# A change to a kernel

A Trainium2 kernel in raw Bass. Each change is traced through the code before it is run; then its result is given, and at the end why.

## The inputs

From the reference program:

~~~python
D_MODEL = 1024
BATCH = 1
SEQ = 256
DEPTH = 2
GRID_W = 64
CTX_LEN = 256
EPS = 1e-6
ROPE_BASE = 10000.0
ATTN_BLOCK = 128
A_HEADS = 4
A_DK = 128
A_DV = 128
A_WIDTH = A_HEADS * A_DK
HGRN_CHUNK = 16
B_HEADS = 4
B_HALF = 64
B_DV = 2 * B_HALF
B_WIDTH = B_HEADS * B_DV
EVEN_IN = 5 * A_WIDTH + 3 * B_WIDTH
C_HEADS = 16
C_KV_HEADS = 4
C_HEAD_DIM = 64
C_WINDOW = 128
ODD_IN = (C_HEADS + 2 * C_KV_HEADS) * C_HEAD_DIM
N_EXPERTS = 16
N_GROUPS = 4
EXPERTS_PER_GROUP = N_EXPERTS // N_GROUPS
TOP_K = 2
D_EXPERT = 1024
MOE_BLOCK = 128
N_EVEN = (DEPTH + 1) // 2
N_ODD = DEPTH // 2
F32 = jnp.float32
DEPTH_2 = 1
F_GROUP_W = 128
F_WIDTH = D_MODEL // 2
F_GROUPS = F_WIDTH // F_GROUP_W
D_INNER = (3 * D_MODEL) // 2
SSD_HEAD_DIM = 64
SSD_HEADS = D_INNER // SSD_HEAD_DIM
SSD_GROUPS = 4
D_STATE = 128
CONV_W = 3
CHUNK = 128
CONV_CH = D_INNER + 2 * SSD_GROUPS * D_STATE
N_BRANCH = 2
P_IN = F_WIDTH + D_INNER + CONV_CH + 2 * SSD_HEADS + N_BRANCH * D_MODEL
EC_FACTOR = 2
def setup_inputs(seed=0):
    out = dict(first_inputs(seed))
    for name, value in second_inputs(seed + 1).items():
        if name != "x":
            out[name + "_2"] = value
    return out
def setup_inputs(seed=0):
    import zlib
    import numpy as np
    out = dict(_drawn_inputs(seed))
    spreads = {}
    factors = {'hgrn_lb_logits': 3.872,
     'hgrn_onorm_g': 3.215,
     'swa_sink': 8.0,
     'norm_ffn_post_2': 4.029,
     'd_skip_2': 2.953}
    for name, (base, spread) in spreads.items():
        noise = np.random.default_rng([zlib.crc32(name.encode()), seed]).standard_normal(out[name].shape)
        drawn = base * np.exp(spread * noise) if base else spread * noise
        out[name] = __import__('jax').numpy.asarray(drawn.astype(out[name].dtype))
    for name, factor in factors.items():
        out[name] = (out[name] * factor).astype(out[name].dtype)
    return out
~~~

## The kernel

This version passes the check below. Parts that the changes do not touch are left out, as marked.

~~~python
import math
import numpy as np
import concourse.bass as bass
from concourse import mybir
P = 128
D = 1024
NS = 5
SLOT = 8 * 512
F32 = mybir.dt.float32
U32 = mybir.dt.uint32
I32 = mybir.dt.int32
F32R = mybir.dt.float32r
ALU = mybir.AluOpType
ACT = mybir.ActivationFunctionType
AX = mybir.AxisListType
# ... lines 16 to 18 left out
C_ID, C_LE, C_LT, C_GE, C_COS, C_SIN, C_ROT, C_NF, C_NB = 0, 128, 256, 384, 512, 768, 1024, 1152, 1280
# ... lines 20 to 76 left out
        self.sem, self.base, self.step = sem, base, step
# ... lines 78 to 82 left out
    def new(self, name, by, step=1):
        idle = self.idle.setdefault(by, [])
        if idle:
            sem, base = idle.pop(0)
        else:
            self.made += 1
            sem, base = self.nc.alloc_semaphore(f"{name}_{self.made}"), 0
        sig = Sig(sem, base, step)
        sig.by = by
        return sig
    def retire(self, total, *sigs):
        for s in sigs:
            self.idle[s.by].append((s.sem, s.base + s.step * total))
class Steps:
    def __init__(self, eng, sem):
        self.eng, self.sem, self.n = eng, sem, 0
    def add(self, ins):
        ins.then_inc(self.sem, 1)
        self.n += 1
    @property
    def now(self):
        return self.sem, self.n
    def settle(self, ins):
        self.add(ins)
        self.eng.wait_ge(self.sem, self.n)
# ... lines 108 to 110 left out
        self.slot, self.use, self.prev, self.order, self.count = [], [], [], [], {"pe": 0, "dve": 0}
    def add(self, key, src, by, k=8, width=512):
        self.at[key] = len(self.rows)
        self.rows.append((src, by, k, width))
        self.order.append(self.count[by])
        self.count[by] += 1
# ... lines 117 to 135 left out
def program(nc, I, out):
    pe, dve, act, pool, sp = nc.tensor, nc.vector, nc.scalar, nc.gpsimd, nc.sync
    S = Signals(nc)
    vs = Steps(dve, nc.alloc_semaphore("vector_step"))
# ... lines 140 to 161 left out
    X = fixed("X", 4 * D).rearrange("p (c d) -> p c d", c=4)
    MOD = fixed("MOD", D, parts=12)
    KC = fixed("KC", C_KEEP + 3)[:, 0:C_KEEP]
# ... lines 165 to 174 left out
    ident = KC[:, C_ID:C_ID + P]
    PS = nc.alloc_psum_tensor("PS", [P, 4096], F32)[:, :]
    def bank(i, n=1):
        return PS[:, i * 512:(i + n) * 512]
    def room(name, words, at, dt=F32, parts=P):
        assert at + words <= ROOM, (name, at + words)
        return tile(name, words, A0 + at, dt, parts)
    def chunked(a, c):
        return a.rearrange("p (c n) -> p c n", c=c)
# ... lines 184 to 192 left out
    def mm(o, l, r, start, stop, **kw):
        return pe.matmul(o, l, r, start=start, stop=stop, **kw)
    W = Pieces()
# ... lines 196 to 268 left out
        s, (_, _, k, width) = W.slot[n], W.rows[n]
# ... lines 270 to 292 left out
    def sync_pieces(start, end):
        for n in range(start, end):
            src, by, k, width = W.rows[n]
# ... lines 296 to 300 left out
            dst, _ = piece(next_key[n])
            sp.dma_start(dst, src).then_inc(landed(n)[0], 16)
    next_key = {n: key for key, n in W.at.items()}
    class Cut:
# ... lines 305 to 322 left out
        def vector(self, i):
            if i >= self.n:
                return
            w, _ = self.weights(i)
# ... lines 327 to 361 left out
    def two(a):
        return a.rearrange("p (c t) -> p c t", c=2)
    def of_chunk(parts, c):
        return tuple((lambda k, a=a: a[:, k, c * P:(c + 1) * P]) for a in parts)
    def normed(chunks, shift, scale, H, HT, rs, squares, there=()):
        n = len(chunks)
        groups = [r for r in range(2) if any(c // 2 == r for c in chunks)]
        squared, rooted, odd = S.new("squared", "act"), S.new("rooted", "act"), S.new("odd_turned", "act")
        meant, made, even = S.new("meant", "dve"), S.new("made", "dve"), S.new("even_turned", "dve")
        spread, turned = S.new("spread", "pe"), S.new("turned", "pe")
# ... lines 372 to 435 left out
    def small(n):
        small_top[0] += n
        return column(small_top[0] - n, n)
# ... lines 439 to 445 left out
    MODS = []
    for tag, half, bias, gains, dst, js in (
            ("ada0", 0, I["ada_b"][0], ((2, I["norm_mix_g"][0]), (8, I["norm_ffn_g"][0])), None, range(2)),
            ("ada0", 0, I["ada_b"][0], ((2, I["norm_mix_g"][0]), (8, I["norm_ffn_g"][0])), M0, range(2, 6)),
            ("ada1", 0, I["ada_b"][1], ((2, I["norm_mix_g"][1]), (8, I["norm_ffn_g"][1])), M1, range(6)),
            ("ada2", 1, I["b_mod_2"][0], ((2, I["norm_mix_pre_2"][0]), (4, I["norm_mix_post_2"][0]),
                                          (8, I["norm_ffn_pre_2"][0]), (10, I["norm_ffn_post_2"][0])), M2, range(6))):
# ... lines 453 to 465 left out
    def mod_gpsimd(u):
        _, _, bias, gains, _, _, h = MODS[u]
        _, GB, br = mod_tiles(u)
# ... lines 469 to 479 left out
    def mod_tensor(u):
        tag, half, _, _, _, js, h = MODS[u]
        sums, _, br = mod_tiles(u)
# ... lines 483 to 500 left out
    def mod_vector(u):
        tag, _, _, _, dst, js, h = MODS[u]
        sums, GB, _ = mod_tiles(u)
        for _ in js:
# ... lines 505 to 512 left out
    def mod_scalar(u):
        _, _, _, _, dst, js, h = MODS[u]
        _, GB, _ = mod_tiles(u)
        for _ in js:
# ... lines 517 to 521 left out
        for _ in g:
# ... lines 523 to 710 left out
    def level_tiles(d, c):
        _, _, ee, kk, qq, _, _, _ = hgrn_tiles[d]
# ... lines 713 to 737 left out
            ins.then_inc(R["summed"].sem, 1)
# ... lines 739 to 805 left out
    def hgrn_scalar(d):
# ... lines 807 to 809 left out
        for step, c in enumerate(chunk_order(d)):
            es, _ = level_tiles(d, c)
# ... lines 812 to 824 left out
                    ins.then_inc(R["exped"].sem, 1)
# ... lines 826 to 838 left out
    def hgrn_tensor(d):
        kt_, cum, ee, kk, qq, A_, tA, Sf = hgrn_tiles[d]
        S_, R = h4(Sf), recur[d]
        for step, c in enumerate(chunk_order(d)):
            Qf = Q[:, c, :, :].rearrange("p h t -> p (h t)")
            _, ws = level_tiles(d, c)
# ... lines 845 to 861 left out
                    last.then_inc(R["scored"].sem, 1)
# ... lines 863 to 951 left out
    rope_t = room("rope", 256, 9216)
# ... lines 953 to 959 left out
    gate_used, lam_summed, raw = S.new("gate_used", "dve"), S.new("lambda_summed", "dve"), S.new("raw_taken", "dve")
    roped, rope_made = S.new("roped", "dve"), S.new("rope_made", "pe")
    cutB = Cut(in_units[1], 16, cut_bufs)
    NZ = XROWS // P
# ... lines 964 to 992 left out
    def project_b_vector():
        def rope(dst, i, b):
# ... lines 995 to 1037 left out
    def project_b_tensor():
        def rope(src, i, b):
# ... lines 1040 to 1068 left out
    YC = chunked(room("YC", 2048, 2048), 4)
    Pm = [[room("weights", 512, 12032 + 2048 * m + 512 * i) for i in range(4)] for m in range(2)]
    aT = [room("weights_T", 512, 16128 + 512 * i) for i in range(2)]
    small_top[0] = 392
    sts = [small(8) for _ in range(4)]
    ss = small(16)
    scored, maxed = S.new("scored", "pe"), S.new("maxed", "dve")
    exped, mixed = S.new("exped", "act"), S.new("mixed", "dve")
    turned, valued = S.new("turned", "pe"), S.new("valued", "pe")
    even_taken, odd_taken, y_taken = S.new("even_taken", "dve"), S.new("odd_taken", "act"), S.new("y_taken", "dve")
# ... lines 1079 to 1081 left out
    def staggered(n, *stages):
        for i in range(n + len(stages) - 1):
            for k, stage in enumerate(stages):
                if stage and 0 <= i - k < n:
                    stage(i - k)
    def diff_tensor():
        def scores(u):
            qi, h = divmod(u, 4)
            k0, nk = keys_of(qi)
            if u > 1:
                pe.wait_ge(*exped(u - 2))
            for m in range(2):
                pr = slice(64 * m, 64 * m + 64)
                mm(bank(2 * (u % 2) + m)[:, 0:nk], QA[pr, h, qi * P:(qi + 1) * P], KA[pr, h, k0:k0 + nk],
                   True, True).then_inc(scored.sem, 1)
        def turn(u):
# ... lines 1098 to 1100 left out
            if u > 1:
                pe.wait_ge(*(even_taken, odd_taken)[u % 2](u // 2 - 1))
            for j in range(nk // P):
                last = pe.transpose(b[:, j * P:(j + 1) * P], Pm[0][u % 4][:, j * P:(j + 1) * P], ident)
            last.then_inc(turned.sem, 1)
        def values(u):
            qi, h = divmod(u, 4)
            k0, nk = keys_of(qi)
            pe.wait_ge(*(even_taken, odd_taken)[u % 2](u // 2))
            if h == 0 and qi > 1:
                pe.wait_ge(*y_taken(qi - 2))
# ... lines 1112 to 1114 left out
            last.then_inc(valued.sem, 1)
        staggered(16, scores, None, None, turn, values)
    def diff_scalar():
        def exps(u):
            nk, st = keys_of(u // 4)[1], sts[u % 4]
            act.wait_ge(*maxed(u))
            for m in range(2):
                ins = act.activation(Pm[m][u % 4][:, 0:nk], bank(2 * (u % 2) + m)[:, 0:nk], ACT.Exp,
                                     bias=st[:, m:m + 1], scale=0.125, accum_out=st[:, 2 + m:3 + m])
            ins.then_inc(exped.sem, 1)
        def take(u):
            nk = keys_of(u // 4)[1]
            if u % 2:
                act.wait_ge(*turned(u))
                if u > 1:
                    act.wait_ge(*valued(u - 2))
                act.copy(aT[1][:, 0:nk], bank(5)[:, 0:nk]).then_inc(odd_taken.sem, 1)
# ... lines 1132 to 1134 left out
    def diff_vector():
        def maxima(u):
            nk, st = keys_of(u // 4)[1], sts[u % 4]
            if u > 3:
                dve.wait_ge(*turned(u - 4))
            for m in range(2):
                dve.wait_ge(*scored(2 * u + m))
                vs.add(dve.tensor_reduce(st[:, m:m + 1], bank(2 * (u % 2) + m)[:, 0:nk], AX.X, ALU.max))
            dve.wait_ge(*vs.now)
            dve.tensor_scalar(st[:, 0:2], st[:, 0:2], -0.125, None, ALU.mult).then_inc(maxed.sem, 1)
        def mix(u):
            nk, st = keys_of(u // 4)[1], sts[u % 4]
            a0, a1 = (Pm[m][u % 4][:, 0:nk] for m in range(2))
            dve.wait_ge(*exped(u))
# ... lines 1149 to 1152 left out
        def take(u):
            nk = keys_of(u // 4)[1]
            if u % 2 == 0:
                dve.wait_ge(*turned(u))
                if u > 1:
                    dve.wait_ge(*valued(u - 2))
                dve.tensor_copy(aT[0][:, 0:nk], bank(4)[:, 0:nk]).then_inc(even_taken.sem, 1)
        def keep(u):
            if u % 4 == 3:
                dve.wait_ge(*valued(u))
                dve.tensor_copy(YB[:, u // 4, :], bank(6 + u // 4 % 2)).then_inc(y_taken.sem, 1)
        dve.wait_ge(*sub_in(0))
        staggered(16, maxima, None, mix, take, keep)
        dve.wait_ge(*y_taken(3))
        for c in allc:
            vs.add(dve.tensor_tensor(Pm[0][c], YB[:, c, :], YB[:, c, :], ALU.mult))
        dve.wait_ge(*vs.now)
        for c in allc:
            vs.add(dve.tensor_reduce(ss[:, 4 * c:4 * c + 4], h4(Pm[0][c]), AX.X, ALU.add))
        dve.wait_ge(*vs.now)
# ... lines 1173 to 1196 left out
    added, gained = S.new("added", "dve"), S.new("gained", "dve")
    x_squared = S.new("x_squared", "act")
# ... lines 1199 to 1217 left out
    def wo_scalar():
        for t in range(8):
            c, j = t // 2, 4 * (t % 2)
            act.wait_ge(*y_turned(t))
            act.copy(YP_[0][:, j:j + 4, c * P:(c + 1) * P], chunked(bank(t), 4)).then_inc(y_high.sem, 1)
        for i in range(8):
            cutW.scalar(i)
        for c in allc:
            act.wait_ge(*gained(4 + c))
            if c:
                act.wait_ge(*x_squared(c - 1))
            act.activation(SQ, X[:, c, :], ACT.Square, accum_out=XS[:, c:c + 1]).then_inc(x_squared.sem, 1)
    def wo_vector():
# ... lines 1231 to 1241 left out
        for h in range(2):
# ... lines 1243 to 1247 left out
            for c in allc:
                k = 4 * h + c
                if k > 1:
                    dve.wait_ge(*gained(k - 2))
                dve.tensor_tensor(branch[c % 2], bank(k), gate_rows[c // 2][:, sl], ALU.mult).then_inc(added.sem, 1)
                dve.wait_ge(*added(k))
                dve.tensor_tensor(X[:, c, sl], X[:, c, sl], branch[c % 2], ALU.add).then_inc(gained.sem, 1)
# ... lines 1255 to 1264 left out
    def routed(layer, chunks, BL, zeroed, resume):
# ... lines 1266 to 1411 left out
        class Blocks:
# ... lines 1413 to 1442 left out
            def unit(self, i):
                m, j = divmod(i, 24)
                w, there, _ = self[m, "gud"[j // 8], j // 4 % 2]
# ... lines 1446 to 1456 left out
        def wide_turn_tensor(B, t, src):
# ... lines 1458 to 1461 left out
            last.then_inc(B.turned.sem, 1)
        def wide_turn_scalar(B, t, dst, j):
            act.wait_ge(*B.turned(t))
            act.copy(dst[0][:, j:j + 4, :], chunked(bank(6 + t % 2), 4)).then_inc(B.high.sem, 1)
# ... lines 1466 to 1516 left out
        def wide_out_scalar(B, m):
# ... lines 1518 to 1520 left out
            act.copy(yo[m % 2][:, 512:1024], bank(5)).then_inc(B.y[1].sem, 1)
# ... lines 1522 to 1616 left out
        def narrow_in_tensor(B, m):
# ... lines 1618 to 1620 left out
            for i in range(8):
                last = pe.transpose(bank(4)[:, i * 64:(i + 1) * 64], xe[m % 2][0:64, i * P:(i + 1) * P], ident[0:64, 0:64])
            last.then_inc(B.x_turned.sem, 1)
        def narrow_in_scalar(B, m):
            act.wait_ge(*B.x_turned(m))
            act.copy(xeT[m % 2], chunked(bank(4), 8)).then_inc(B.x_taken.sem, 1)
        def narrow_pair(B, m, mt, T, b):
            for part in range(2):
                w, there, _ = B[m, mt, part]
# ... lines 1630 to 1635 left out
        def narrow_tensor(B, m):
# ... lines 1637 to 1649 left out
            for j in range(4):
                last = pe.transpose(bank(5)[:, j * P:(j + 1) * P], hid[i][:, j * P:(j + 1) * P], ident)
# ... lines 1652 to 1681 left out
        def fetch(m):
            if m > 1:
                pool.wait_ge(*(B.turned(B.turn_of(m - 2, "x") + 1) if wide else B.x_turned(m - 2)))
# ... lines 1685 to 1721 left out
        def more_sync(m):
            expert = nc.sync.value_load(OE[0:1, m:m + 1], min_val=0, max_val=15)
            if m > 1:
                sp.wait_ge(*(B2.turned(B2.turn_of(m - 2, "x") + 1) if wide else B2.x_turned(m - 2)))
# ... lines 1726 to 1773 left out
        if wide:
            S.retire(64, B.turned, B.high, B.low)
# ... lines 1776 to 1778 left out
        R = [room("row", D, D * i) for i in range(2 * nch)]
        fg = room("final_g", D, 8192)
# ... lines 1781 to 1785 left out
        gained, x_squared = S.new("gained", "dve"), S.new("x_squared", "act")
        def combine_gpsimd():
# ... lines 1788 to 1794 left out
            if layer:
                pool.dma_start(fg, to_all(I["final_norm_g"], D)).then_inc(fg_in.sem, 16)
            pool.wait_ge(*gate_spread(len(groups) - 1))
            pool.dma_start(MOD, (M1, M2)[layer]).then_inc(mod_in2.sem, 16)
        def combine_tensor():
            for r in groups:
                for h in range(2):
                    last = mm(bank(2 * r + h), ident[0:12, 10 + r:11 + r].to_broadcast([12, P]),
                              MOD[:, h * 512:h * 512 + 512], True, True)
                last.then_inc(gate_spread.sem, 1)
        def combine_scalar():
            for i in range(nch):
                act.wait_ge(*row_in[i](1))
                act.mul(R[2 * i + 1], R[2 * i + 1], wk[1][:, i:i + 1]).then_inc(scaled.sem, 1)
            for i, c in enumerate(chunks):
                act.wait_ge(*gained(i))
                if i:
                    act.wait_ge(*x_squared(i - 1))
                act.activation(SQ, X[:, c, :], ACT.Square, accum_out=XS[:, c:c + 1]).then_inc(x_squared.sem, 1)
        def combine_vector():
            for i, c in enumerate(chunks):
# ... lines 1816 to 1820 left out
                dve.tensor_tensor(X[:, c, :], X[:, c, :], a, ALU.add).then_inc(gained.sem, 1)
# ... lines 1822 to 1824 left out
        combine_vector()
        sp.wait_ge(*row_in[0 if layer else nch - 1](1))
        sync_pieces(*resume)
        for eng in (pe, act, dve):
            meet(eng)
        S.retire(2, *row_in)
        S.retire(len(groups), gate_spread)
        S.retire(nch, scaled, gained, x_squared)
        return mod_in2(0), fg_in(0) if layer else None, fg
    mod_there, _, _ = routed(0, allc, P, xp_zero(2 * NZ - 17), (end0, end0 + 10))
    HT = chunked(room("HT", 8 * 512, 0), 8)
    H = chunked(room("H", 4 * D, 4096), 4)
# ... lines 1837 to 1851 stand in the diff
    norm1 = normed(allc, 0, 2, H, HT, XS, None, there=(mod_there,))
    def qkv_done(u):
        return consumed(W.at["qkv", u // 4 if u < 8 else 2]) if u in (3, 7, 15) else projected(u - (u > 3) - (u > 7))
    def qkv_dst(u):
        return QC[:, u, :] if u < 8 else KK[:, u - 8, :] if u < 12 else VC[:, u - 12, :]
    def qkv_gpsimd():
        after_meeting(pool, met[pe].n)
        pool.dma_start(swa, two(I["consts"][:, C_SWA:C_SWA + 1024])).then_inc(swa_in.sem, 16)
        pool.dma_start(sink, to_all(I["swa_sink"][0], 16)).then_inc(sink_in.sem, 16)
    def qkv_tensor():
        def rope(r):
            pe.wait_ge(*raw(r))
            if r > 3:
                pe.wait_ge(*roped(r - 4))
            mm(bank(4 + r % 4)[:, 0:256], KC[:, C_ROT:C_ROT + P], qkv_dst(r)[:, 0:256], True, True).then_inc(rope_made.sem, 1)
        for s in norm1.ready:
            pe.wait_ge(*s)
        for u in range(16):
# ... lines 1870 to 1872 left out
            if u > 3:
                pe.wait_ge(*raw(u - 4))
            b = bank(u % 4)
            for half in range(2 if 8 <= u < 12 else 1):
                for c in range(8):
                    if u < 8:
                        last = mm(b[:, 0:256], w[:, c, u % 4 * P:(u % 4 + 1) * P], HT[:, c, 0:256], c == 0, c == 7)
                    elif u < 12:
                        last = mm(b[64 * half:64 * half + 64, :], w[:, c, 64 * (u - 8):64 * (u - 7)], HT[:, c, :], c == 0, c == 7)
                    else:
                        last = mm(b[:, 0:256], HT[:, c, (u - 12) * P:(u - 11) * P], w[:, c, 256:512], c == 0, c == 7)
            last.then_inc(used.sem if u in (3, 7, 15) else projected.sem, 1)
            if 0 < u < 13:
                rope(u - 1)
# ... lines 1887 to 1893 stand in the diff
            dve.wait_ge(*rope_made(r))
            if r:
                dve.wait_ge(*roped(r - 1))
            vs.add(dve.tensor_tensor(rope_t, bank(4 + r % 4)[:, 0:256], KC[:, C_SIN:C_SIN + 256], ALU.mult))
            vs.settle(dve.tensor_tensor(a, a, KC[:, C_COS:C_COS + 256], ALU.mult))
            dve.tensor_tensor(a, a, rope_t, ALU.add).then_inc(roped.sem, 1)
    qkv_gpsimd()
    norm1.tensor()
    norm1.scalar()
    norm1.vector()
    qkv_tensor()
    qkv_scalar()
    qkv_vector()
    for eng in (pe, act, dve):
        meet(eng)
# ... lines 1909 to 2017 stand in the diff
            for c in xc:
                for k in range(8):
# ... lines 2020 to 2037 stand in the diff
        for h in range(2):
            sl = slice(h * 512, h * 512 + 512)
            for c in xc:
                k = 2 * h + c
                dve.wait_ge(*(consumed(W.at["owo", h]) if c else projected(h)))
                if k > 1:
                    dve.wait_ge(*gained(k - 2))
                dve.tensor_tensor(branch[c], bank(4 * (1 - h) + c), gate_row[:, sl], ALU.mult).then_inc(added.sem, 1)
                dve.wait_ge(*added(k))
                dve.tensor_tensor(X[:, c, sl], X[:, c, sl], branch[c], ALU.add).then_inc(gained.sem, 1)
    owo_tensor()
    owo_scalar()
# ... lines 2050 to 2057 stand in the diff
    def second_inputs_gpsimd():
        after_meeting(pool, met[pe].n)
        pool.dma_start(X[:, 2:4, :], I["ctx_2"][0].rearrange("(c p) d -> p c d", p=P)).then_inc(x2_in.sem, 16)
        pool.dma_start(cwr[0:60, :], I["conv_w_2"][0].rearrange("k (c p) -> (k c) p", p=P)).then_inc(cw_in.sem, 16)
        pool.dma_start(cwr[60:80, :], I["conv_b_2"][0].rearrange("(c p) -> c p", p=P)).then_inc(cw_in.sem, 16)
        pool.dma_start(dtb, to_all(I["dt_bias_2"][0].rearrange("a b -> (a b)"), 48)).then_inc(ssd_in.sem, 16)
        pool.dma_start(alog, to_all(I["a_log_2"][0].rearrange("a b -> (a b)"), 48)).then_inc(ssd_in.sem, 16)
        pool.dma_start(dsk, to_all(I["d_skip_2"][0], 24)).then_inc(ssd_in.sem, 16)
    def wide_ring_sync():
        for i in range(3):
            wide_slots[5 + i] = room("ring", SLOT, ROOM - (3 - i) * SLOT)
        after_meeting(sp, met[pe].n)
        sync_pieces(end0 + 2 * NS, end1)
# ... lines 2071 to 2075 left out
    def last_norm_vector():
        dve.tensor_scalar(XS[:, 0:2], XS[:, 0:2], 1.0 / D, EPS, ALU.mult, ALU.add).then_inc(last_scaled.sem, 1)
        dve.wait_ge(*last_rooted(0))
        vs.settle(dve.reciprocal(XS[:, 0:2], XS[:, 0:2]))
        dve.wait_ge(*fg_there)
        for c in xc:
            dve.scalar_tensor_tensor(out=X[:, c, :], in0=X[:, c, :], scalar=XS[:, c:c + 1], in1=fg,
# ... lines 2083 to 2090 left out
    H = chunked(room("H", 4 * D, 4096), 4)
# ... lines 2092 to 2099 left out
    rs2 = small(8)
    DT, U, DA, AC, NA, EA, WS, ET = (small(192) for _ in range(8))
# ... lines 2102 to 2110 left out
    even_taken, odd_taken = S.new("even_taken", "dve"), S.new("odd_taken", "act")
# ... lines 2112 to 2117 left out
    def conv_tensor():
# ... lines 2119 to 2128 left out
        def turn(ch):
            if ch < 16:
                pe.wait_ge(*conv_silu(ch))
                if ch > 1:
                    pe.wait_ge(*(even_taken, odd_taken)[ch % 2](ch // 2 - 1))
                for c in allc:
                    last = pe.transpose(bank(4 + ch % 2)[:, c * P:(c + 1) * P], conv_dst(ch)[:, c * P:(c + 1) * P], ident)
                last.then_inc(conv_turned.sem, 1)
        def sums(ch):
            if ch == 0:
                pe.wait_ge(*dt_made(0))
                for d in range(2):
                    tri = KC[:, (C_LE, C_GE)[d]:(C_LE, C_GE)[d] + P]
                    mm(v4(bank(6)[:, 0:192])[:, :, 24 * d:24 * d + 24], tri, v4(DA)[:, :, 24 * d:24 * d + 24], True, True)
                mm(bank(6)[:, 192:384], ones, DA, True, True).then_inc(sums_made.sem, 1)
# ... lines 2144 to 2146 left out
        pe.transpose(bank(6)[:, 0:80], cwr[0:80, :], ident[0:80, 0:80]).then_inc(cw_turned.sem, 1)
# ... lines 2148 to 2153 left out
        staggered(20, convolve, None, turn, sums)
    def conv_scalar():
        def scale(ch):
# ... lines 2157 to 2160 left out
            act.activation(cv[ch % 4][:, 0:T], bank(ch % 4)[:, 0:T], ACT.Identity, bias=cw[:, 60 + ch:61 + ch],
# ... lines 2162 to 2166 left out
        def take(ch):
            if ch < 16 and ch % 2:
                act.wait_ge(*conv_turned(ch))
                act.copy(turn_dst(ch), chunked(bank(5), 4)).then_inc(odd_taken.sem, 1)
        def sums(ch):
            if ch == 0:
                act.wait_ge(*sums_taken(0))
                act.activation(ET, bank(6)[:, 192:384], ACT.Exp)
                act.activation(WS, WS, ACT.Exp)
                act.activation(EA, AC, ACT.Exp).then_inc(sums_exped.sem, 1)
        act.wait_ge(*dt_negated(0))
        acts.settle(act.activation(U, U, ACT.Exp))
        act.activation(U, U, ACT.Ln, bias=1.0)
        act.activation(alog, alog, ACT.Exp).then_inc(dt_exped.sem, 1)
        act.wait_ge(*cw_taken(0))
        staggered(20, scale, silu, take, sums)
    def conv_vector():
        def mix(ch):
# ... lines 2185 to 2193 left out
            dve.wait_ge(*vs.now)
# ... lines 2195 to 2198 left out
        def take(ch):
            if ch < 16 and ch % 2 == 0:
                dve.wait_ge(*conv_turned(ch))
                dve.tensor_copy(turn_dst(ch), chunked(bank(4), 4)).then_inc(even_taken.sem, 1)
        def sums(ch):
            if ch == 0:
                dve.wait_ge(*sums_made(0))
                vs.settle(dve.tensor_copy(AC, bank(6)[:, 0:192]))
                dve.tensor_tensor(WS, bank(6)[:, 192:384], AC, ALU.subtract).then_inc(sums_taken.sem, 1)
                dve.wait_ge(*sums_exped(0))
                dve.tensor_tensor(WS, WS, DT, ALU.mult)
                vs.settle(dve.tensor_scalar(NA, AC, -1.0, None, ALU.mult))
# ... lines 2211 to 2214 left out
        vs.settle(dve.tensor_tensor(v4(DT), v4(bank(7)[:, 0:192]), dtb.unsqueeze(1).to_broadcast([P, 4, 48]), ALU.add))
# ... lines 2216 to 2221 left out
        dve.tensor_tensor(v4(DA), v4(DT), alog.unsqueeze(1).to_broadcast([P, 4, 48]), ALU.mult).then_inc(dt_made.sem, 1)
        staggered(20, mix, None, take, sums)
# ... lines 2224 to 2236 left out
    S.retire(8, even_taken, odd_taken)
    def heads(a):
        return a.rearrange("p (h d) -> p h d", d=64)
    def by_head(a, c, d, g):
        return a[:, c * 48 + d * 24 + 6 * g:c * 48 + d * 24 + 6 * g + 6].unsqueeze(2).to_broadcast([P, 6, 64])
# ... lines 2242 to 2259 left out
    def states_vector():
        n, made_by = 0, []
        for k, (way, d, c, first) in enumerate(STATES):
            b = bank(4 * (k % 2), 4)
            if way == "to":
                if n > 1:
                    dve.wait_ge(*op_made(made_by[n - 2]))
                dve.tensor_tensor(heads(XWs[n % 2]), heads(XH[:, c, :]),
                                  WS[:, c * 48 + d * 24:c * 48 + d * 24 + 24].unsqueeze(2).to_broadcast([P, 24, 64]),
# ... lines 2269 to 2280 left out
                if not first:
                    dve.wait_ge(*vs.now)
# ... lines 2283 to 2311 left out
    def within_tensor(c):
        def decays(u):
# ... lines 2314 to 2316 left out
            for hh in range(2):
                for d in range(2):
                    o = bank(v % 3)[:, (hh * 2 + d) * P:(hh * 2 + d + 1) * P]
                    col = c * 48 + d * 24 + 2 * u + hh
                    mm(o, DA[:, col:col + 1].to_broadcast([P, P]), KC[:, (C_LE, C_GE)[d]:(C_LE, C_GE)[d] + P], True, False)
                    last = mm(o, ident, KC[:, (C_NF, C_NB)[d]:(C_NF, C_NB)[d] + P], False, True)
# ... lines 2323 to 2338 left out
        staggered(12, decays, None, None, products)
    def within_scalar(c):
        for u in range(12):
# ... lines 2342 to 2345 left out
            for hh in range(2):
                for d in range(2):
                    col = c * 48 + d * 24 + 2 * u + hh
                    sl = slice((hh * 2 + d) * P, (hh * 2 + d + 1) * P)
                    ins = act.activation(decay[v % 3][:, sl], bank(v % 3)[:, sl], ACT.Exp, bias=NA[:, col:col + 1])
            ins.then_inc(decay_exped.sem, 1)
    def within_vector(c):
        def weigh(u):
# ... lines 2354 to 2361 left out
            dve.wait_ge(*vs.now)
# ... lines 2363 to 2367 left out
            dve.wait_ge(*vs.now)
            dve.tensor_tensor(two(ww), two(ww), CB[:, u // 3 * P:(u // 3 + 1) * P].unsqueeze(1).to_broadcast([P, 2, P]),
                              ALU.mult).then_inc(weighed.sem, 1)
        def add(u):
            g = u // 3
            if u % 3 == 2:
                y = Y2[:, c, g * 384:(g + 1) * 384]
                dve.wait_ge(*y_made(12 * c + u))
                dve.tensor_tensor(y, y, bank(4 + g % 2)[:, 0:384], ALU.add).then_inc(y_added.sem, 1)
# ... lines 2377 to 2382 left out
        vs.settle(dve.tensor_tensor(heads(xd), heads(XH[:, c, :]), dsk.unsqueeze(2).to_broadcast([P, 24, 64]), ALU.mult))
        vs.settle(dve.tensor_tensor(Y2[:, c, :], Y2[:, c, :], xd, ALU.add))
        staggered(12, weigh, None, add)
# ... lines 2386 to 2397 left out
    dft, bgt = room("dft", 1280, 17408), room("gate_bias", 2 * D, 18688, parts=1)
    small_top[0] = 0
    rs = small(8)
# ... lines 2401 to 2404 left out
    even_taken, odd_taken = S.new("even_taken", "dve"), S.new("odd_taken", "act")
# ... lines 2406 to 2411 left out
    def z_tensor():
# ... lines 2413 to 2419 left out
        for c in xc:
            pe.wait_ge(*y_normed(c))
            for j in range(3):
                t = 3 * c + j
                for i in range(4):
                    k = 4 * j + i
                    last = pe.transpose(bank(t)[:, i * P:(i + 1) * P], Y2[:, c, k * P:(k + 1) * P], ident)
# ... lines 2427 to 2430 left out
    def z_scalar():
# ... lines 2432 to 2437 left out
        for c in xc:
# ... lines 2439 to 2441 left out
            act.activation(junk, Y2[:, c, :], ACT.Square, accum_out=rs[:, c:c + 1]).then_inc(y_squared.sem, 1)
        act.wait_ge(*y_scaled(0))
        act.activation(rs[:, 0:2], rs[:, 0:2], ACT.Sqrt).then_inc(y_rooted.sem, 1)
        for t in (1, 3, 5):
            act.wait_ge(*y_turned(t))
            act.copy(y_turn_dst(t), chunked(bank(t), 4)).then_inc(odd_taken.sem, 1)
    def z_vector():
# ... lines 2449 to 2461 left out
        for t in (0, 2, 4):
            dve.wait_ge(*y_turned(t))
            dve.tensor_copy(y_turn_dst(t), chunked(bank(t), 4)).then_inc(even_taken.sem, 1)
# ... lines 2465 to 2480 left out
    even_taken, odd_taken = S.new("even_taken", "dve"), S.new("odd_taken", "act")
# ... lines 2482 to 2543 left out
    def branch_scalar():
        for k in range(1, 18, 2):
            act.wait_ge(*branch_made(k))
            act.copy(BRANCH_DST[k], branch_bank(k)[:, 0:branch_width(k)]).then_inc(odd_taken.sem, 1)
    def branch_vector():
        for k in range(0, 18, 2):
            dve.wait_ge(*branch_made(k))
            dve.tensor_copy(BRANCH_DST[k], branch_bank(k)[:, 0:branch_width(k)]).then_inc(even_taken.sem, 1)
# ... lines 2552 to 2564 left out
    even_taken, odd_taken = S.new("even_taken", "dve"), S.new("odd_taken", "act")
    y_squared, y_scaled, y_rooted = S.new("y_squared", "act"), S.new("y_scaled", "dve"), S.new("y_rooted", "act")
    gained, x_squared = S.new("gained", "dve"), S.new("x_squared", "act")
    def gate_tensor():
# ... lines 2569 to 2585 left out
        pe.wait_ge(*even_taken(1))
        pe.wait_ge(*odd_taken(1))
# ... lines 2588 to 2597 left out
    def gate_scalar():
# ... lines 2599 to 2604 left out
        for t in (1, 3):
            act.wait_ge(*m_turned(t))
            act.copy(MT[:, 4:8, t // 2 * P:(t // 2 + 1) * P], chunked(bank(t), 4)).then_inc(odd_taken.sem, 1)
        for h in range(2):
            act.wait_ge(*consumed(W.at["wout", h]))
            act.copy(SB[:, 1, h * 512:h * 512 + 512], bank(5 + 2 * h)).then_inc(odd_taken.sem, 1)
        for c in xc:
            act.wait_ge(*((even_taken, odd_taken)[c](3)))
            if c:
                act.wait_ge(*y_squared(0))
            act.activation(junk, SB[:, c, :], ACT.Square, accum_out=rs[:, c:c + 1]).then_inc(y_squared.sem, 1)
        act.wait_ge(*y_scaled(0))
        act.activation(rs[:, 0:2], rs[:, 0:2], ACT.Sqrt).then_inc(y_rooted.sem, 1)
        for c in xc:
            act.wait_ge(*gained(c))
            if c:
                act.wait_ge(*x_squared(0))
            act.activation(SQ, X[:, c, :], ACT.Square, accum_out=XS[:, c:c + 1]).then_inc(x_squared.sem, 1)
    def gate_vector():
# ... lines 2624 to 2635 left out
        for t in (0, 2):
            dve.wait_ge(*m_turned(t))
            dve.tensor_copy(MT[:, 0:4, t // 2 * P:(t // 2 + 1) * P], chunked(bank(t), 4)).then_inc(even_taken.sem, 1)
        for h in range(2):
            dve.wait_ge(*out_made(h))
            dve.tensor_copy(SB[:, 0, h * 512:h * 512 + 512], bank(4 + 2 * h)).then_inc(even_taken.sem, 1)
        dve.wait_ge(*y_squared(1))
        dve.tensor_scalar(rs[:, 0:2], rs[:, 0:2], 1.0 / D, EPS, ALU.mult, ALU.add).then_inc(y_scaled.sem, 1)
# ... lines 2644 to 2646 left out
        for c in xc:
            vs.settle(dve.scalar_tensor_tensor(out=SB[:, c, :], in0=SB[:, c, :], scalar=rs[:, c:c + 1], in1=bank(0, 2),
                                               op0=ALU.mult, op1=ALU.mult))
            dve.tensor_tensor(X[:, c, :], X[:, c, :], SB[:, c, :], ALU.add).then_inc(gained.sem, 1)
# ... lines 2651 to 2680 left out
    even_taken, odd_taken = S.new("even_taken", "dve"), S.new("odd_taken", "act")
# ... lines 2682 to 2690 left out
    def choice_tensor():
# ... lines 2692 to 2711 left out
        for c in xc:
            pe.wait_ge(*(even_taken, odd_taken)[c](0))
# ... lines 2714 to 2716 left out
    def choice_scalar():
        act.wait_ge(*shifted(0))
        act.activation(af, af, ACT.Exp).then_inc(af_exped.sem, 1)
        for k in (1, 3, 5, 7):
            act.wait_ge(*xe_made(k))
            act.copy(XE[:, k, :], bank(k)).then_inc(odd_taken.sem, 1)
        act.wait_ge(*sw_turned(1))
        act.copy(SWT[:, :, P:2 * P], chunked(bank(1), 4)).then_inc(odd_taken.sem, 1)
    def choice_vector():
# ... lines 2726 to 2728 left out
        dve.tensor_tensor(a3, a3, rm.unsqueeze(2).to_broadcast([P, 2, 16]), ALU.subtract).then_inc(shifted.sem, 1)
# ... lines 2730 to 2732 left out
        dve.tensor_tensor(a3, a3, rm.unsqueeze(2).to_broadcast([P, 2, 16]), ALU.mult).then_inc(af_made.sem, 1)
# ... lines 2734 to 2752 left out
        for k in (0, 2, 4, 6):
            dve.wait_ge(*xe_made(k))
            dve.tensor_copy(XE[:, k, :], bank(k)).then_inc(even_taken.sem, 1)
        dve.wait_ge(*sw_turned(0))
        dve.tensor_copy(SWT[:, :, 0:P], chunked(bank(0), 4)).then_inc(even_taken.sem, 1)
# ... lines 2758 to 2772 left out
    ye_taken, summed = S.new("ye_taken", "act"), S.new("tokens_summed", "pe")
    even_taken, odd_taken, gate_spread = S.new("even_taken", "dve"), S.new("odd_taken", "act"), S.new("gate_spread", "pe")
    f_squared, f_scaled, f_rooted = S.new("f_squared", "act"), S.new("f_scaled", "dve"), S.new("f_rooted", "act")
    finished, out_stored = S.new("finished", "dve"), S.new("out_stored", "act_q", 16)
    def experts_tensor():
# ... lines 2778 to 2813 left out
        last.then_inc(summed.sem, 1)
# ... lines 2815 to 2817 left out
    def experts_scalar():
        for g in range(4):
# ... lines 2820 to 2822 left out
            for h in range(2):
                act.wait_ge(*consumed(W.at[2, 4 * g + 3, "d", 1]))
                act.copy(YE[:, g, h * 512:h * 512 + 512], bank(4 + h)).then_inc(ye_taken.sem, 1)
        act.wait_ge(*summed(0))
        for c in xc:
            act.copy(F2[:, c, 512:1024], bank(2 + c)).then_inc(odd_taken.sem, 1)
# ... lines 2829 to 2885 left out
~~~

## The check

Each version is built for the chip and then run in the instruction-level simulator with its race detector on. The run must end, and the outputs must be finite and agree with the reference within bounds. A version can fail by a data race, a semaphore race, a deadlock, NaN or inf, wrong values, a read of memory that it has not written, or a refusal by the build. The simulator fills memory that was never written with NaN and refuses most reads of bytes that still belong to an earlier tile. The race detector takes semaphore waits and drains, with what follows from them, as order. Queue order serves between TensorE's matmuls and transposes, except in the row-tile case below; on another engine it does not order a compute instruction's write after an earlier compute instruction's read, whatever the distance. It also counts as data races, when nothing orders them, two engines on one PSUM bank and 32-partition quadrant, reads included; two matmuls from different row tiles of one tiling mode into one bank and quadrant; and two Pool instructions in which different Q7 cores both read or both write the same 16 partitions, the cores being counted from each operand's start partition. A wait on an engine's compute instruction covers its earlier compute instructions. Most reads of SBUF or PSUM bytes last written under another tensor's name are refused, padding included.

## Change 1, to the kernel above

~~~diff
--- before.py
+++ after.py
@@ -1837,15 +1837,15 @@
     QC = chunked(room("QC", 2048, 4096), 8)
     KK = chunked(room("KK", 2048, 6144), 4)
     VC = chunked(room("VC", 1024, 8192), 4)
-    YC = chunked(room("YC", 2 * D, 9216), 2)
+    YT1 = chunked(room("YT1", 8 * 256, 9216), 8)
     swa = two(room("window", 1024, 11264))
     Sx = [room("weights", 512, 12288 + 512 * i) for i in range(4)]
-    aT = [room("weights_T", 512, 14336 + 512 * i) for i in range(2)]
-    rope_t = room("rope", 256, 15360)
+    aT = [[room("weights_T", 512, 14336 + 2048 * i + 512 * j) for j in range(4)] for i in range(2)]
+    diag = [room("shares", P, 18432 + P * i) for i in range(4)]
+    rope_t = room("rope", 256, 18944)
     small_top[0] = 0
     sink = small(16)
     sts = [small(4) for _ in range(4)]
-    rr = [small(16) for _ in range(2)]
     swa_in, sink_in = S.new("window_in", "pool_q", 16), S.new("sink_in", "pool_q", 16)
     projected, rope_made = S.new("projected", "pe"), S.new("rope_made", "pe")
     raw, roped = S.new("raw", "act"), S.new("roped", "dve")
@@ -1887,7 +1887,10 @@
     def qkv_scalar():
         for u in range(16):
             act.wait_ge(*qkv_done(u))
-            act.copy(qkv_dst(u), bank(u % 4)[:, 0:512 if 8 <= u < 12 else 256]).then_inc(raw.sem, 1)
+            if u < 8:
+                act.mul(qkv_dst(u), bank(u % 4)[:, 0:256], 0.125).then_inc(raw.sem, 1)
+            else:
+                act.copy(qkv_dst(u), bank(u % 4)[:, 0:512 if u < 12 else 256]).then_inc(raw.sem, 1)
     def qkv_vector():
         for r in range(12):
             a = qkv_dst(r)[:, 0:256]
@@ -1909,109 +1912,110 @@
     S.retire(13, projected)
     S.retire(12, rope_made, roped)
     S.retire(16, raw)
-    scored, biased, exped = S.new("scored", "pe"), S.new("biased", "dve"), S.new("exped", "act")
-    turned, valued = S.new("turned", "pe"), S.new("valued", "pe")
-    even_taken, odd_taken, y_taken = S.new("even_taken", "dve"), S.new("odd_taken", "act"), S.new("y_taken", "dve")
+    scored, masked, biased, exped = (S.new(n, by) for n, by in (("scored", "pe"), ("masked", "dve"), ("biased", "dve"), ("exped", "act")))
+    summed, turned, valued = S.new("summed", "dve"), S.new("turned", "pe"), S.new("valued", "pe")
+    even_taken, odd_taken, y_taken = S.new("even_taken", "dve"), S.new("odd_taken", "act"), S.new("y_taken", "act")
+    def head_of(u):
+        return u // 16, u % 16, u // 4
+    value_bank = bank(7)[:, 0:256]
     def window_tensor():
         def scores(u):
-            qi, h = divmod(u, 16)
+            qi, h, g = head_of(u)
             pr = slice(64 * (h % 2), 64 * (h % 2) + 64)
-            if u > 3:
-                pe.wait_ge(*biased(u - 4))
-            mm(bank(u % 4), QC[pr, h // 2, qi * P:(qi + 1) * P], KK[pr, h // 4, :], True, True).then_inc(scored.sem, 1)
+            if u > 2:
+                pe.wait_ge(*exped(u - 3))
+            mm(bank(u % 3), QC[pr, h // 2, qi * P:(qi + 1) * P], KK[pr, h // 4, :], True, True).then_inc(scored.sem, 1)
         def turn(u):
-            b = bank(4 + u % 2)
-            pe.wait_ge(*exped(u))
-            if u > 1:
-                pe.wait_ge(*(even_taken, odd_taken)[u % 2](u // 2 - 1))
+            qi, h, g = head_of(u)
+            pe.wait_ge(*summed(u))
             for j in range(4):
-                last = pe.transpose(b[:, j * P:(j + 1) * P], Sx[u % 4][:, j * P:(j + 1) * P], ident)
+                if g and h % 4 == 0:
+                    pe.wait_ge(*(even_taken, odd_taken)[j % 2](2 * g - 2 + j // 2))
+                last = mm(bank(3 + j)[:, h % 4 * P:(h % 4 + 1) * P], Sx[u % 4][:, j * P:(j + 1) * P], diag[u % 4], True, True)
             last.then_inc(turned.sem, 1)
         def values(u):
-            h = u % 16
-            o8 = h % 8 * 64
-            pe.wait_ge(*(even_taken, odd_taken)[u % 2](u // 2))
-            if h % 8 == 0 and u > 8:
-                pe.wait_ge(*y_taken(u // 8 - 2))
-            for j in range(4):
-                last = mm(bank(6 + u // 8 % 2)[:, o8:o8 + 64], aT[u % 2][:, j * P:(j + 1) * P],
-                          VC[:, j, 64 * (h // 4):64 * (h // 4) + 64], j == 0, j == 3)
-            last.then_inc(valued.sem, 1)
+            qi, h, g = head_of(u)
+            if h % 4 == 3:
+                if g:
+                    pe.wait_ge(*y_taken(g - 1))
+                for j in range(4):
+                    pe.wait_ge(*(even_taken, odd_taken)[j % 2](2 * g + j // 2))
+                    for odd in range(2):
+                        last = mm(value_bank[64 * odd:64 * odd + 64, :], VC[:, j, 64 * (h // 4):64 * (h // 4) + 64],
+                                  aT[g % 2][j].rearrange("p (a b q) -> p a b q", a=2, b=2)[:, :, odd, :], j == 0, j == 3)
+                last.then_inc(valued.sem, 1)
         staggered(32, scores, None, turn, values)
     def window_scalar():
         def exps(u):
-            s, st = Sx[u % 4], sts[u % 4]
+            qi, h, g = head_of(u)
+            st = sts[u % 4]
             act.wait_ge(*biased(u))
-            act.activation(s, s, ACT.Exp, bias=st[:, 0:1], accum_out=st[:, 1:2])
-            act.activation(st[:, 2:3], sink[:, u % 16:u % 16 + 1], ACT.Exp, bias=st[:, 0:1]).then_inc(exped.sem, 1)
+            if u > 3:
+                act.wait_ge(*turned(u - 4))
+            act.activation(Sx[u % 4], bank(u % 3), ACT.Exp, bias=st[:, 0:1], accum_out=st[:, 1:2])
+            act.activation(st[:, 2:3], sink[:, h:h + 1], ACT.Exp, bias=st[:, 0:1]).then_inc(exped.sem, 1)
         def take(u):
-            if u % 2:
+            qi, h, g = head_of(u)
+            if h % 4 == 3:
                 act.wait_ge(*turned(u))
-                if u > 1:
-                    act.wait_ge(*valued(u - 2))
-                act.copy(aT[1], bank(5)).then_inc(odd_taken.sem, 1)
-        staggered(32, exps, None, take)
+                if g > 1:
+                    act.wait_ge(*valued(g - 2))
+                for j in (1, 3):
+                    act.copy(aT[g % 2][j], bank(3 + j)).then_inc(odd_taken.sem, 1)
+        def keep(u):
+            qi, h, g = head_of(u)
+            if h % 4 == 3:
+                act.wait_ge(*valued(g))
+                act.copy(YT1[:, h // 2 - 1:h // 2 + 1, qi * P:(qi + 1) * P], two(value_bank)).then_inc(y_taken.sem, 1)
+        staggered(32, exps, None, take, None, keep)
     def window_vector():
         def biases(u):
-            qi, h = divmod(u, 16)
-            s, st = Sx[u % 4], sts[u % 4]
+            qi, h, g = head_of(u)
+            st = sts[u % 4]
             dve.wait_ge(*scored(u))
+            far = bank(u % 3)[:, (1 - qi) * P:(2 - qi) * P]
+            dve.tensor_tensor(far, far, swa[:, qi, (1 - qi) * P:(2 - qi) * P], ALU.add).then_inc(masked.sem, 1)
+            dve.wait_ge(*masked(u))
+            vs.settle(dve.tensor_reduce(st[:, 0:1], bank(u % 3), AX.X, ALU.max))
+            dve.tensor_scalar(st[:, 0:1], st[:, 0:1], sink[:, h:h + 1], -1.0, ALU.max, ALU.mult).then_inc(biased.sem, 1)
+        def sums(u):
+            st = sts[u % 4]
+            dve.wait_ge(*exped(u))
             if u > 3:
                 dve.wait_ge(*turned(u - 4))
-            vs.settle(dve.scalar_tensor_tensor(out=s, in0=bank(u % 4), scalar=0.125, in1=swa[:, qi, :], op0=ALU.mult, op1=ALU.add))
-            vs.settle(dve.tensor_reduce(st[:, 0:1], s, AX.X, ALU.max))
-            dve.tensor_scalar(st[:, 0:1], st[:, 0:1], sink[:, h:h + 1], -1.0, ALU.max, ALU.mult).then_inc(biased.sem, 1)
+            vs.settle(dve.tensor_tensor(st[:, 1:2], st[:, 1:2], st[:, 2:3], ALU.add))
+            vs.settle(dve.reciprocal(st[:, 1:2], st[:, 1:2]))
+            dve.tensor_scalar(diag[u % 4], ident, st[:, 1:2], None, ALU.mult).then_inc(summed.sem, 1)
         def take(u):
-            qi, h = divmod(u, 16)
-            st = sts[u % 4]
-            dve.wait_ge(*exped(u))
-            vs.settle(dve.tensor_tensor(st[:, 1:2], st[:, 1:2], st[:, 2:3], ALU.add))
-            vs.add(dve.reciprocal(rr[qi][:, h:h + 1], st[:, 1:2]))
-            if u % 2 == 0:
+            qi, h, g = head_of(u)
+            if h % 4 == 3:
                 dve.wait_ge(*turned(u))
-                if u > 1:
-                    dve.wait_ge(*valued(u - 2))
-                dve.tensor_copy(aT[0], bank(4)).then_inc(even_taken.sem, 1)
-        def keep(u):
-            qi, h = divmod(u, 16)
-            if h % 8 == 7:
-                dve.wait_ge(*valued(u))
-                dve.wait_ge(*vs.now)
-                dve.tensor_tensor(YC[:, qi, (h - 7) * 64:(h + 1) * 64].rearrange("p (h d) -> p h d", h=8),
-                                  bank(6 + u // 8 % 2).rearrange("p (h d) -> p h d", h=8),
-                                  rr[qi][:, h - 7:h + 1].unsqueeze(2).to_broadcast([P, 8, 64]), ALU.mult).then_inc(y_taken.sem, 1)
+                if g > 1:
+                    dve.wait_ge(*valued(g - 2))
+                for j in (0, 2):
+                    dve.tensor_copy(aT[g % 2][j], bank(3 + j)).then_inc(even_taken.sem, 1)
         dve.wait_ge(*swa_in(0))
         dve.wait_ge(*sink_in(0))
-        staggered(32, biases, None, take, keep)
+        staggered(32, biases, sums, take)
     window_tensor()
     window_scalar()
     window_vector()
     for eng in (pe, act, dve):
         meet(eng)
-    S.retire(32, scored, biased, exped, turned, valued)
+    S.retire(32, scored, masked, biased, exped, summed, turned)
     S.retire(16, even_taken, odd_taken)
-    S.retire(4, y_taken)
+    S.retire(8, valued, y_taken)
     S.retire(1, swa_in, sink_in)
     xc = (0, 1)
-    YT1 = chunked(room("YT1", 8 * 256, 0), 8)
     gate_row = room("gate_row", D, 4096)
     branch = [room("branch", 512, 5120 + 512 * i) for i in range(2)]
-    turned, even_taken, odd_taken = S.new("turned", "pe"), S.new("even_taken", "dve"), S.new("odd_taken", "act")
     gate_spread, gate_taken = S.new("gate_spread", "pe"), S.new("gate_taken", "dve")
     projected, added, gained = S.new("projected", "pe"), S.new("added", "dve"), S.new("gained", "dve")
     x_squared = S.new("x_squared", "act")
     def owo_tensor():
-        for t in range(4):
-            c, g = divmod(t, 2)
-            for i in range(4):
-                k = 4 * g + i
-                last = pe.transpose(bank(t)[:, i * P:(i + 1) * P], YC[:, c, k * P:(k + 1) * P], ident)
-            last.then_inc(turned.sem, 1)
         for h in range(2):
             last = mm(bank(6 + h), ident[0:12, 4:5].to_broadcast([12, P]), MOD[:, h * 512:h * 512 + 512], True, True)
         last.then_inc(gate_spread.sem, 1)
-        pe.wait_ge(*even_taken(1))
-        pe.wait_ge(*odd_taken(1))
         for h in range(2):
             w, n = piece(("owo", h))
             pe.wait_ge(*landed(n))
@@ -2020,18 +2024,12 @@
                     last = mm(bank(4 * (1 - h) + c), YT1[:, k, c * P:(c + 1) * P], w[:, k, :], k == 0, k == 7)
                 last.then_inc(used.sem if c else projected.sem, 1)
     def owo_scalar():
-        for t in (1, 3):
-            act.wait_ge(*turned(t))
-            act.copy(YT1[:, 4:8, t // 2 * P:(t // 2 + 1) * P], chunked(bank(t), 4)).then_inc(odd_taken.sem, 1)
         for c in xc:
             act.wait_ge(*gained(2 + c))
             if c:
                 act.wait_ge(*x_squared(c - 1))
             act.activation(SQ, X[:, c, :], ACT.Square, accum_out=XS[:, c:c + 1]).then_inc(x_squared.sem, 1)
     def owo_vector():
-        for t in (0, 2):
-            dve.wait_ge(*turned(t))
-            dve.tensor_copy(YT1[:, 0:4, t // 2 * P:(t // 2 + 1) * P], chunked(bank(t), 4)).then_inc(even_taken.sem, 1)
         dve.wait_ge(*gate_spread(0))
         dve.tensor_copy(gate_row, bank(6, 2)).then_inc(gate_taken.sem, 1)
         dve.wait_ge(*gate_taken(0))
@@ -2050,8 +2048,8 @@
     owo_vector()
     for eng in (pe, act, dve):
         meet(eng)
-    S.retire(4, turned, added, gained)
-    S.retire(2, even_taken, odd_taken, projected, x_squared)
+    S.retire(4, added, gained)
+    S.retire(2, projected, x_squared)
     S.retire(1, gate_spread, gate_taken)
     cw, cwr, dtb, alog, dsk = (column(a, n) for a, n in ((1976, 80), (2056, 128), (2184, 48), (2232, 48), (2280, 24)))
     x2_in, cw_in, ssd_in = S.new("x2_in", "pool_q", 16), S.new("conv_in", "pool_q", 16), S.new("ssd_in", "pool_q", 16)
~~~

### Trace

**Step 1. Hunks in order.**
- Tiles: YC becomes YT1 (8 chunks of 256 words at 9216). aT becomes 2×4 tiles (14336 to 18432). diag is four 128-word tiles (18432 to 18944). rope_t moves to 18944. rr goes.
- qkv_scalar: the eight q units use `act.mul(..., 0.125)`; k and v are still copied.
- Window tensor: scores in banks 0-2, turned weights in banks 3-6 by matmul with diag, values in bank 7 once per four heads.
- Window scalar: exps read PSUM; take covers j=1,3; keep writes YT1.
- Window vector: mask added in PSUM, new stage sums, take covers j=0,2, keep removed.
- Retire counts: masked and summed added, valued and y_taken at 8.
- owo: the YC transposes, their copies and waits, and their signals are gone.

**Step 2. Space and overlap.** The top is 18944+256 = 19200 words. A later phase places `gate_bias` at 18688+2048 = 20736 under the same `room` assertion, so ROOM holds it. YT1 ends at 11264, where swa begins; swa ends at 12288, where Sx begins; Sx ends at 14336; aT[1][3] ends at 18432. Nothing overlaps. In owo, gate_row and branch occupy 4096 to 6144, clear of YT1. The wide ring is filled only behind `after_meeting(sp, met[pe].n)` in code following owo. The definition of the five ordinary ring slots is left out.

**Step 3. Score banks.** PE writes bank u%3 and, for u>2, waits `exped(u - 3)`. For u=0,1,2 the phase meeting precedes. At u=3, bank 0 is reused after exped(0), ACT's second instruction, which covers its bank read. Does DVE still touch bank 0? Its mask add and reduce precede biased(0), which ACT awaited. Even and odd heads use different row tiles (0-63, 64-127), but u and u+1 use different banks, and u and u+3 are separated by that exped wait. At u=31, bank 1 waits exped(28). No bank conflict here.

**Step 4. DVE in place.** `dve.tensor_tensor(far, far, swa...)` has one PSUM input and one SBUF input, with fp32 output to PSUM, which is legal. The reduce follows `masked(u)`, and the next scalar op follows a settle. For qi=0 far is columns 128:256; for qi=1 it is 0:128. Does that drop mask entries inside the own chunk or the context? A two-sided window of 128 leaves the same 128-token block fully open, and context keys are presumably open. The swa table's contents and the reference mask are left out, so this stays unproved either way. Scale: 0.125 on q passes through the linear rotation; mask and sink are unscaled, as before.

**Step 5. Statistics and Sx.** DVE writes st0 for u=4 after scored(4), hence after exped(1), which covers exps(0)'s reads. ACT rewrites st1, st2 and Sx[0] at u=4 after turned(0); PE reached that after summed(0), which follows all DVE reads of st1. diag[0] is rewritten at u=4 after turned(0). The three DVE ops in sums are linked by two settles. ACT reads sink after biased, itself behind DVE's `sink_in` wait. The removed DVE wait on turned(u-4) in biases protected the write of Sx, which DVE no longer writes; ACT now carries it.

**Step 6. Turn.** With lhsT = Sx[q, k-block] and rhs = diag, out[k,q] = Sx[q,k]/sum[q], a normalised transpose. Each start=True matmul is complete alone; clearing bits over the bank leaves earlier columns' data intact, as the Trainium skill's PSUM page states. At u=4 (g=1), j=0..3 wait even(0), odd(0), even(1), odd(1), matching take's copies of banks 3,4,5,6. At g=7 they wait indices 12 and 13. aT[g%2] is rewritten after valued(g-2), its last reader two groups back.

**Step 7. Values.** At h=3 the group is kv head 0. The outputs are partitions 0-63 and 64-127 of bank 7, 256 columns each, accumulated over j with start at j=0. Do interleaved starts spoil each other? They lie in different quadrants, and the zero region is bank × quadrants written, so they do not. The moving operand is [128, 2, 128], columns 0-127 and 256-383 for even heads, 128-255 and 384-511 for odd: 256 elements against a [64, 256] output. Element counts agree although the dimension lists differ. Nothing printed shows the builder requiring equal dimension lists, and the Trainium skill does not say; that remains a residual risk. `two(value_bank)` then matches YT1[:, 0:2, qi*P...]. Head 2k lands in chunk k's lower half and 2k+1 in its upper half, the feature order the old transposes of YC gave. At h=15 the chunks are 6:8.

**Step 8. Bank 7 reuse.** The g=1 values wait y_taken(0), ACT's copy. Before the loop, bank 7 belonged to rope, behind the meeting. ACT signals y_taken eight times and PE signals valued eight times, matching `S.retire(8, valued, y_taken)`. Even and odd taken reach 16 each; the other six reach 32.

**Step 9. Deadlock.** PE round i runs scores(i), turn(i-3), values(i-4). DVE runs biases(i), sums(i-1), take(i-2). ACT runs exps(i), take(i-2), keep(i-4).
- Round 5: DVE and ACT take(3) wait turned(3), issued in PE round 6 behind scores(6), which needs exped(3), already issued in ACT round 3. summed(3) came in DVE round 4. PE round 5's turn(2) needs only summed(2). No loop.
- PE round 7: turn(4) needs the takes from round 5, then values(3) needs the same takes. ACT keep(3) in round 7 follows exps(7), which needs scored(7), ahead of turn(4) on PE.
- PE round 11: values(7) waits y_taken(0) from ACT round 7.
- Tail: turn(31) is in PE round 34, after DVE sums(31) in round 32. DVE and ACT take(31), in round 33, wait on it, and nothing ahead of turn(31) waits for them. values(31) is in PE round 35 and ACT keep(31) follows. It drains.

**Step 10. owo removals.** The removed waits even_taken(1) and odd_taken(1) covered YT1 copies. Its writer is now ACT before `meet(eng)` for pe, act and dve, which stands between the phases. The matmuls use banks 4,5 then 0,1, while gate spread uses 6,7. `gate_spread` is still awaited by DVE. projected counts 2, added and gained 4, x_squared 2: all match the retires.

**Step 11. Moved rope_t.** It is written by DVE before its read, the settle after it covers that write, and the wait on roped(r-1) protects reuse.

**Step 12. Weighing.** No printed line yields a race, hang or unwritten read. The riskiest new access is the bank-7 value group with two interleaved accumulations, closed by the per-quadrant zero region and the `y_taken(g - 1)` wait. What remains open is the hidden mask contents and the builder's view of a 3-D moving operand with a 2-D output. The forecast is a pass.

Verdict before the run: it passes the check (chance of passing: 80 in 100).

### Result

The version passed the check. It also gave the right result on a Trainium2 chip.

## Why change 1 passed

A near version failed with a data race:

~~~text
PsumBankConflict: PSUM bank conflict (core 0): PE WRITE(PS) and the earlier Activation READ(PS) both use PSUM bank 7, partitions 0-31, and nothing orders them: the earlier instruction is Activation instruction #918 and engine PE is only synchronized with Activation instructions through #917.
Prior Instruction I-14534 : ACT TensorCopy wait:S[s_made_0_38]>=90 out=[dt.float32@YT1_107_13583_set+1152:[[2048, 128], [256, 2], [1, 128]]] in=[dt.float32@PS_set+3584:[[4096, 128], [1, 256]]]  update:S[grow_exp_1_53]++1
[cut]
~~~

From that version to this one:

~~~diff
--- before.py
+++ after.py
@@ -1918,6 +1918,5 @@
     def head_of(u):
         return u // 16, u % 16, u // 4
-    def value_bank(g):
-        return bank(7)[:, 256 * (g % 2):256 * (g % 2) + 256]
+    value_bank = bank(7)[:, 0:256]
     def window_tensor():
         def scores(u):
@@ -1938,10 +1937,10 @@
             qi, h, g = head_of(u)
             if h % 4 == 3:
-                if g > 1:
-                    pe.wait_ge(*y_taken(g - 2))
+                if g:
+                    pe.wait_ge(*y_taken(g - 1))
                 for j in range(4):
                     pe.wait_ge(*(even_taken, odd_taken)[j % 2](2 * g + j // 2))
                     for odd in range(2):
-                        last = mm(value_bank(g)[64 * odd:64 * odd + 64, :], VC[:, j, 64 * (h // 4):64 * (h // 4) + 64],
+                        last = mm(value_bank[64 * odd:64 * odd + 64, :], VC[:, j, 64 * (h // 4):64 * (h // 4) + 64],
                                   aT[g % 2][j].rearrange("p (a b q) -> p a b q", a=2, b=2)[:, :, odd, :], j == 0, j == 3)
                 last.then_inc(valued.sem, 1)
@@ -1968,5 +1967,5 @@
             if h % 4 == 3:
                 act.wait_ge(*valued(g))
-                act.copy(YT1[:, h // 2 - 1:h // 2 + 1, qi * P:(qi + 1) * P], two(value_bank(g))).then_inc(y_taken.sem, 1)
+                act.copy(YT1[:, h // 2 - 1:h // 2 + 1, qi * P:(qi + 1) * P], two(value_bank)).then_inc(y_taken.sem, 1)
         staggered(32, exps, None, take, None, keep)
     def window_vector():
~~~

The easiest place to break was PSUM bank 7, which PE fills once per four heads and ACT's `keep` drains. The line that holds it is `pe.wait_ge(*y_taken(g - 1))`, before every group after the first.

The near version split bank 7 into halves by `g % 2` and waited only for `y_taken(g - 2)`. Disjoint columns do not help: the PSUM page and the message both work by bank and 32-partition quadrant.

The message names the copy to `YT1` offset 1152 = 4·256 + 128: chunk 4, `qi` 1, hence h = 11, u = 27, g = 6. The PE write is then likely the first j = 0 matmul of g = 7. In ACT round 31, `exps(31)` directly precedes `keep(27)`. PE's `turn(31)` waits `summed(31)`, which follows `exped(31)`, so PE is ordered only through #917, likely the last instruction of `exps(31)`, while the copy is #918. The later wait on `odd_taken` would cover the copy, but the j = 0 matmuls come before it.

For groups 1 to 6, `turn(4g+4)` runs ahead of `values(4g+3)` and waits on a sum after `exped(4g+4)`, which lies behind `keep(4g-1)` on ACT. So only the last group was exposed; the new wait closes it.

The trace in hindsight. The forecast was right. Step 8 decided it, with `y_taken(0)` before g = 1; it did not show that the last group is the one that needs this wait.

Step 9 is false in its PE rounds. "turn(i-3), values(i-4)" should be `turn(i-2)`, `values(i-3)`, from `staggered(32, scores, None, turn, values)`. So "turned(3), issued in PE round 6" is round 5, behind `scores(5)` and `exped(2)`; round 5's turn is `turn(3)`, not "turn(2)". `turn(4)` and `values(3)` are in round 6, not 7, so "scored(7), ahead of turn(4) on PE" is reversed. "PE round 11: values(7)" is 10; `turn(31)` is in 33, not "34"; `values(31)` in 34, not "35". It still drains.

The result settles the mask and the 3-D moving operand. The ring's base slots rested on left-out lines.

To carry over. When a change makes one engine refill a PSUM bank that another drains, check that the write waits for the latest read of that bank and quadrant, whatever the columns, and trace the last group, where the steady loop's incidental order ends.
